# A change to a kernel

A Trainium2 kernel in raw Bass. Each change is traced through the code before it is run; then its result is given, and at the end why.

## The inputs

From the reference program:

~~~python
D_MODEL = 1024
BATCH = 1
SEQ = 512
DEPTH = 1
N_META = 16
D_CONV_GRP = D_MODEL
CONV_WIDTH = 3
CONV_HEADS = 8
SSD_HEADS = 16
SSD_HEAD_DIM = 64
D_SSD = SSD_HEADS * SSD_HEAD_DIM
SSD_GROUPS = 4
D_STATE = 128
SSD_CONV = 4
CHUNK = 128
D_MIX = D_CONV_GRP + D_SSD
SSD_XBC = D_SSD + 2 * SSD_GROUPS * D_STATE
D_IN_PROJ = 3 * D_CONV_GRP + D_SSD + SSD_XBC + SSD_HEADS
N_EXPERTS = 32
TOP_K = 4
D_FF = D_MODEL
SWIGLU_ALPHA = 1.702
SWIGLU_LIMIT = 7.0
MOE_BLOCK = 128
EPS = 1e-5
kernel_name = "hymba_conv_ssd_moe_layer"
_drawn_inputs = setup_inputs
def setup_inputs(seed: int = 0) -> dict:
    key = jax.random.key(seed)
    ks = jax.random.split(key, 24)
    f32 = jnp.float32
    nrm = lambda k, shp, s: jax.random.normal(k, shp, f32) * s
    dt = jnp.exp(jax.random.uniform(ks[9], (DEPTH, SSD_HEADS), f32)
                 * (jnp.log(0.1) - jnp.log(0.001)) + jnp.log(0.001))
    return {
        "x": nrm(ks[0], (BATCH, SEQ, D_MODEL), 1.0),
        "meta_tokens": nrm(ks[1], (N_META, D_MODEL), 1.0),
        "norm_mix_w": 1.0 + nrm(ks[2], (DEPTH, D_MODEL), 0.02),
        "w_in": nrm(ks[3], (DEPTH, D_MODEL, D_IN_PROJ), D_MODEL ** -0.5),
        "conv_short_w": nrm(ks[4], (DEPTH, CONV_WIDTH, D_CONV_GRP), CONV_WIDTH ** -0.5),
        "conv_norm_w": 1.0 + nrm(ks[5], (DEPTH, D_CONV_GRP), 0.02),
        "ssd_conv_w": nrm(ks[6], (DEPTH, SSD_CONV, SSD_XBC), SSD_CONV ** -0.5),
        "ssd_conv_b": nrm(ks[7], (DEPTH, SSD_XBC), 0.01),
        "ssd_dt_bias": dt + jnp.log(-jnp.expm1(-dt)),
        "ssd_a_log": jnp.log(jax.random.uniform(ks[8], (DEPTH, SSD_HEADS), f32, 1.0, 16.0)),
        "ssd_d": 1.0 + nrm(ks[10], (DEPTH, SSD_HEADS), 0.1),
        "ssd_norm_w": 1.0 + nrm(ks[11], (DEPTH, D_SSD), 0.02),
        "w_out": nrm(ks[12], (DEPTH, D_MIX, D_MODEL), D_MIX ** -0.5),
        "norm_ffn_w": 1.0 + nrm(ks[13], (DEPTH, D_MODEL), 0.02),
        "router_w": nrm(ks[14], (DEPTH, D_MODEL, N_EXPERTS), D_MODEL ** -0.5),
        "router_b": nrm(ks[15], (DEPTH, N_EXPERTS), 0.01),
        "w_gate_up": nrm(ks[16], (DEPTH, N_EXPERTS, D_MODEL, 2 * D_FF), D_MODEL ** -0.5),
        "b_gate_up": nrm(ks[17], (DEPTH, N_EXPERTS, 2 * D_FF), 0.01),
        "w_down": nrm(ks[18], (DEPTH, N_EXPERTS, D_FF, D_MODEL), D_FF ** -0.5),
        "b_down": nrm(ks[19], (DEPTH, N_EXPERTS, D_MODEL), 0.01),
        "norm_final_w": 1.0 + nrm(ks[20], (D_MODEL,), 0.02),
    }
def setup_inputs(seed=0):
    import zlib
    import numpy as np
    out = dict(_drawn_inputs(seed))
    spreads = {}
    factors = {'b_gate_up': 8.0, 'b_down': 8.0, 'norm_final_w': 2.946}
    for name, (base, spread) in spreads.items():
        noise = np.random.default_rng([zlib.crc32(name.encode()), seed]).standard_normal(out[name].shape)
        drawn = base * np.exp(spread * noise) if base else spread * noise
        out[name] = __import__('jax').numpy.asarray(drawn.astype(out[name].dtype))
    for name, factor in factors.items():
        out[name] = (out[name] * factor).astype(out[name].dtype)
    return out
~~~

## The kernel

This version passes the check below. Parts that the changes do not touch are left out, as marked.

~~~python
from contextlib import ExitStack
import numpy as np
import concourse.bass as bass
from concourse import mybir
F32 = mybir.dt.float32
F32R = mybir.dt.float32r
BF16 = mybir.dt.bfloat16
I32 = mybir.dt.int32
U32 = mybir.dt.uint32
ALU = mybir.AluOpType
ACT = mybir.ActivationFunctionType
AX_X = mybir.AxisListType.X
ds = bass.ds
P = 128
D = 1024
KC = D // P
META = 16
SEQ = 512
LEN = META + SEQ
TT = SEQ // P
# ... lines 21 to 23 left out
XBC_TILES = 16
EXPERTS, TOPK = 32, 4
EPS = 1e-5
ALPHA, LIMIT = 1.702, 7.0
BLOCK = 96
BLOCKS_MAX = -(-SEQ // BLOCK)
CAPACITY = BLOCKS_MAX * BLOCK
LIST = 2 * EXPERTS
# ... lines 32 to 35 left out
LANES, LANE = 4, 32
GRANULES = BLOCK // LANE
QUARTER = D // LANES
FF_LANE = D // LANES
FF_BLOCKS = FF_LANE // LANE
SLOTS = 6
HALF = LEN // 2
CHALF = (SEQ + 4) // 2
# ... lines 44 to 50 stand in the diff
class Steps:
    def __init__(self, eng, sem):
        self.eng, self.sem, self.before, self.n = eng, sem, 0, 0
    def done(self, ins):
        ins.then_inc(self.sem, 1)
        self.n += 1
    def settled(self):
        self.eng.wait_ge(self.sem, self.before + self.n)
    def enter(self, i, per):
        self.start, self.per = self.before + self.n, per
        self.before, self.n = i * per + self.start, 0
    def leave(self, times):
        assert self.n == self.per, (self.n, self.per)
        self.before, self.n = self.start + self.per * times, 0
def build(nc, xT_d, xrow_d, par_d, wdt_d, win_d, wout_d, rows_d, rw_d, rb_d, moe_d, bgu_d, bd_d, out_d):
    ctx = ExitStack()
    with ctx:
        def sem(name):
            return ctx.enter_context(nc.semaphore(name))
# ... lines 70 to 77 left out
        late_a = sb("reg_a", [P, XBC_TILES * LEN])
# ... lines 79 to 95 left out
        def view(region, at, *shape):
            n = int(np.prod(shape))
            v = region[:, at:at + n]
            if len(shape) == 2:
                v = v.rearrange("p (a b) -> p a b", a=shape[0])
            if len(shape) == 3:
                v = v.rearrange("p (a b c) -> p a b c", a=shape[0], b=shape[1])
            return v
# ... lines 104 to 129 left out
        pad_tile = view(reg_cs, LEN * (KC + 4), EXPERTS * CAPACITY * 2 // P).bitcast(I32)
        h2 = view(late_a, 0, TT, D)
        w_ffn, w_fin = view(reg_k, 0, D), view(reg_k, D, D)
        x_res = view(reg_x, 0, 2, D)
# ... lines 134 to 140 stand in the diff
        flag = view(late_a, 4928, EXPERTS, BLOCKS_MAX - 1)
        cum = view(late_a, 5120, EXPERTS * (BLOCKS_MAX - 1))
        hit = view(late_a, 5312, EXPERTS * (BLOCKS_MAX - 1))
        hit2 = view(late_a, 5504, EXPERTS * (BLOCKS_MAX - 1))
        gm = view(late_a, 5696, TT, EXPERTS)
# ... lines 146 to 149 left out
        xT = view(moe_f, 1792, KC, BLOCK)
# ... lines 151 to 157 left out
        par = sb("par", [P, PAR_W])
        wdt = view(reg_x, 0, KC * LANE)
        dtk = sb("dtk", [P, 3 * (P + LANE)])
        eps_col = sb("eps_col", [P, 1])
        dec = sb("dec", [P, HEADS])
        ident = sb("ident", [P, P])
        ones = sb("ones", [P, P])
        mask = sb("mask", [P, P])
        lt_bf = sb("lt_bf", [P, P], BF16)
        ones_bf = sb("ones_bf", [P, P], BF16)
        m_bf = sb("m_bf", [P, TT * EXPERTS], BF16)
        rw = sb("rw", [P, KC * EXPERTS])
        rb = sb("rb", [P, EXPERTS])
        iota_e = sb("iota_e", [P, EXPERTS])
        iota_cap = sb("iota_cap", [P, EXPERTS])
# ... lines 173 to 176 left out
        top = sb("top", [P, 8])
        top_i = sb("top_i", [P, 8], U32)
        top_f = sb("top_f", [P, 8])
        gates = sb("gates", [P, TT * TOPK])
        small = sb("small", [P, 8])
        cnt = sb("cnt", [P, EXPERTS])
# ... lines 183 to 187 left out
        blocks = sb("blocks", [P, 2 * LIST + 6], I32)
        idx_raw = sb("idx_raw", [P, GRANULES * 2], I32)
        idx_next = sb("idx_next", [P, GRANULES * 2], I32)
        idx_kept = [sb(f"idx_kept{n}", [P, GRANULES * 2], I32) for n in range(2)]
        idx_now = sb("idx_now", [P, GRANULES * 2], I32)
        lane_off = sb("lane_off", [P, GRANULES * 2], I32)
        bank = ctx.enter_context(nc.psum_tensor("bank", [P, 8, 512], F32))
        xT_in = [sem(f"xT_in{n}") for n in range(4)]
        par_in, rows_in, router_in = sem("par_in"), sem("rows_in"), sem("router_in")
# ... lines 197 to 212 left out
        tok_done, meta_done, meta_x, meta_b = sem("tok_done"), sem("meta_done"), sem("meta_x"), sem("meta_b")
        chunk_ready, arg_ready, score_exp, e_ready = (
            sem("chunk_ready"), sem("arg_ready"), sem("score_exp"), sem("e_ready"))
# ... lines 216 to 218 left out
        yc_ready = sem("yc_ready")
        yz_ready, group_done, ys_ready = sem("yz_ready"), sem("group_done"), sem("ys_ready")
        x_res_in, out_done, h2_ready, h2_ss, n2_ready, n2_out = (
# ... lines 222 to 227 stand in the diff
            sem("rank_done"), sem("pos_ready"), sem("table_out"), sem("list_ready"), sem("list_out"), sem("list_in"))
        idx_in, idx_moved, x_in, xT_ready, lane_ready = (
            sem("idx_in"), sem("idx_moved"), sem("x_in"), sem("xT_ready"), sem("lane_ready"))
# ... lines 231 to 235 left out
        bd_in, gm_ready, gmT_done, gmT_ready, bias_done = (
            sem("bd_in"), sem("gm_ready"), sem("gmT_done"), sem("gmT_ready"), sem("bias_done"))
        yk_in, o_sum, o_ms, o_ready, out_out = (
            [[sem(f"yk_in{n}_{hf}") for n in range(TT)] for hf in range(2)], sem("o_sum"), sem("o_ms"), sem("o_ready"), sem("out_out"))
        diag_ready, part_done = sem("diag_ready"), sem("part_done")
        sp_passed, pool_passed = sem("sp_passed"), sem("pool_passed")
        dve_steps, act_steps, pool_steps = sem("dve_steps"), sem("act_steps"), sem("pool_steps")
# ... lines 243 to 260 left out
        def col(name, at, n=1):
            return par[:, ds(PAR[name] + at, n)]
# ... lines 263 to 266 left out
        def _(sp):
# ... lines 268 to 276 left out
            def hold(sem, value):
                sp.wait_ge(sem, value)
                sp.sem_inc(sp_passed, 1)
# ... lines 280 to 307 left out
            def wout(r, s):
                sp.dma_start(slot(s)[:, 0:2 * D], wout_d[r]).then_inc(w_in[s], 16)
# ... lines 310 to 318 left out
            for r in (6, 7):
                sp.wait_ge(wout_used, r - 5)
# ... lines 321 to 324 left out
            for m in range(TT):
                sp.wait_ge(n2_ready, m + 1)
                sp.dma_start(n2_d[m * P:(m + 1) * P, :], n2b[:, m % 2, :]).then_inc(n2_out[m % 2], 16)
                if m + 2 < TT:
                    sp.dma_start(x_res[:, m % 2, :], xrow_d[(m + 2) * P:(m + 3) * P, :]).then_inc(x_res_in[m % 2], 16)
                if m == 2:
                    for n in range(8):
                        sp.wait_ge(wout_used, 4 + n + 1)
                        if n < 2:
                            wout(n, n)
                        else:
                            q = n % SLOTS
# ... lines 337 to 343 stand in the diff
            sp.dma_start(b_down[0:EXPERTS, :], bd_d).then_inc(bd_in, 16)
            sp.wait_ge(list_ready, 1)
            sp.dma_start(list_d, more_i[0:EXPERTS, 0:2]).then_inc(list_out, 16)
            sp.wait_ge(list_out, 16)
            sp.dma_start(blocks[0:1, 2 * EXPERTS:2 * LIST],
                         list_d.rearrange("(o q) t -> o (q t)", o=1)).then_inc(list_in, 16)
# ... lines 350 to 368 left out
            sp.wait_ge(list_in, 16)
            n_blocks = sp.value_load(blocks[0:1, 2 * LIST + 4:2 * LIST + 5], min_val=EXPERTS, max_val=LIST - 1)
# ... lines 371 to 387 left out
        def _(pool):
# ... lines 389 to 398 left out
            g.affine_select(out=ident[:, :], in_=ident[:, :], compare_op=ALU.not_equal, fill=1.0, base=0,
                            pattern=[[-1, P]], channel_multiplier=1).then_inc(consts, 1)
            g.affine_select(out=mask[:, :], in_=mask[:, :], compare_op=ALU.is_ge, fill=0.0, base=0,
                            pattern=[[1, P]], channel_multiplier=-1).then_inc(consts, 1)
            g.affine_select(out=lt_bf[:, :], in_=ones_bf[:, :], compare_op=ALU.is_gt, fill=0.0, base=0,
                            pattern=[[1, P]], channel_multiplier=-1).then_inc(consts, 1)
            for t, pattern, base in ((iota_e, [[1, EXPERTS]], 0), (iota_cap, [[CAPACITY, EXPERTS]], 0),
                                     (blk_base, [[CAPACITY, EXPERTS], [BLOCK, BLOCKS_MAX - 1]], BLOCK),
                                     (blk_expert, [[1, EXPERTS], [0, BLOCKS_MAX - 1]], 0)):
                g.iota(t[:, :], pattern=pattern, base=base, channel_multiplier=0,
                       allow_small_or_imprecise_dtypes=True).then_inc(consts, 1)
            g.iota(qcol[:, :], pattern=[[1, 1]], base=1, channel_multiplier=1,
                   allow_small_or_imprecise_dtypes=True).then_inc(consts, 1)
            v3 = val[:, :].rearrange("p (m k t) -> p m k t", m=TT, k=TOPK)
            g.iota(v3[:, :, :, 0], pattern=[[P * LANES, TT], [0, TOPK]], base=0, channel_multiplier=LANES).then_inc(consts, 1)
            g.iota(v3[:, :, :, 1], pattern=[[P * LANES, TT], [SEQ * LANES, TOPK]], base=0, channel_multiplier=LANES).then_inc(consts, 1)
            b2 = blocks[:, 0:2 * EXPERTS].rearrange("p (e t) -> p e t", t=2)
            g.iota(b2[:, :, 0], pattern=[[CAPACITY, EXPERTS]], base=0, channel_multiplier=0).then_inc(consts, 1)
            g.iota(b2[:, :, 1], pattern=[[1, EXPERTS]], base=0, channel_multiplier=0).then_inc(consts, 1)
            pool.dma_start(table_d.rearrange("(p r) t -> p (r t)", p=P), pad_tile).then_inc(table_filled, 16)
            def hold(*waits):
                for sem, value in waits:
                    pool.wait_ge(sem, value)
                pool.sem_inc(pool_passed, 1)
            pool.wait_ge(xbc_ready, XBC_TILES)
            g.tensor_copy(chunk, xbc[:, :, META:META + P]).then_inc(chunk_ready, 1)
# ... lines 425 to 435 stand in the diff
                    c = m * TOPK + k
                    g.indirect_dma_start(out=table_d, out_offset=bass.IndirectOffsetOnAxis(ap=pos_i[:, c:c + 1], axis=0),
                                         in_=val[:, 2 * c:2 * c + 2], in_offset=None).then_inc(table_out, 16)
            steps.settled()
            pool.wait_ge(table_out, 16 * TT * TOPK)
# ... lines 441 to 444 left out
            def list_rows(base):
                for l in range(LANES):
                    pool.dma_start(idx_raw[l * LANE:(l + 1) * LANE, :],
                                   table_d[ds(base, BLOCK), :].rearrange("(r g) t -> r (g t)", g=GRANULES)).then_inc(idx_in, 16)
            def lane_rows():
                return g.tensor_tensor(idx_next[:, :], idx_raw[:, :], lane_off[:, :], ALU.add)
            def gather():
                for n in range(GRANULES):
                    g.indirect_dma_start(out=xg[:, n, :], out_offset=None, in_=n2_parts,
                                         in_offset=bass.IndirectOffsetOnAxis(
                                             ap=idx_next[:, 2 * n:2 * n + 1].bitcast(U32), axis=0),
                                         bounds_check=SEQ * LANES - 1, oob_is_err=False).then_inc(x_in, 16)
            def scatter():
                for n in range(GRANULES):
                    g.indirect_dma_start(out=yk_parts, in_=y_sb[:, n, :], in_offset=None,
                                         out_offset=bass.IndirectOffsetOnAxis(
                                             ap=idx_now[:, 2 * n + 1:2 * n + 2].bitcast(U32), axis=0),
                                         bounds_check=TOPK * SEQ * LANES - 1, oob_is_err=False).then_inc(y_out, 16)
# ... lines 463 to 493 stand in the diff
                gather()
                base = pool.value_load(blocks[0:1, ds(2 * j + 8, 1)], min_val=0, max_val=EXPERTS * CAPACITY - BLOCK)
# ... lines 496 to 512 stand in the diff
        def _(act):
            steps = Steps(act, act_steps)
            a = nc.scalar
            act.wait_ge(eps_ready, 1)
            steps.done(a.activation(small[:, 7:8], eps_col[:, :], ACT.Sqrt))
# ... lines 518 to 521 left out
            act.sem_inc(free_a, 1)
            act.sem_inc(free_b, 1)
            a.activation(t1.rearrange("p (h l) -> p h l", h=2), bank[:, 0:2, 0:HALF], ACT.Sqrt, scale=1.0 / D,
                         bias=eps_col[:, 0:1]).then_inc(rs_root, 1)
            def split(n, done, s, t, here=None):
# ... lines 527 to 530 left out
                a.copy(w_hi[:, n % 2, :], slot(s)[:, t * KC * P:(t + 1) * KC * P]).then_inc(wh_ready, 1)
            split(0, None, 0, 0, 16)
            split(1, None, 1, 0, 16)
            for c in range(KC):
                act.wait_ge(norm_ready, c + 1)
                a.copy(n_hi[:, c, :], nT[:, c, :]).then_inc(nh_ready, 1)
# ... lines 537 to 548 left out
            def gated(i, t):
                act.wait_ge(conv_ready, i * A_TILES + t + 1)
                a.activation(xbc[:, ds(i * A_TILES + t, 1), :].rearrange("p o l -> p (o l)"), conv_acc[:, 0:LEN],
                             ACT.Silu).then_inc(xbc_ready, 1)
# ... lines 553 to 573 left out
            with act.Fori(0, TT) as i:
# ... lines 575 to 604 left out
                for t in range(2):
                    act.wait_ge(free[t], freed(4))
                    a.activation(sqb[:, t, 0:SEQ], sqb[:, t, 0:SEQ], ACT.Sqrt).then_inc(rs_root, 1)
            def group_root(g):
                act.wait_ge(rs_raw, g + 1)
                rt = (sq_odd if g % 2 else sqb)[:, 0, 0:SEQ]
                a.activation(rt, rt, ACT.Sqrt).then_inc(rs_root, 1)
# ... lines 612 to 633 left out
            def root(m):
                act.wait_ge(h2_ready, m + 1)
                a.activation(junk, h2[:, m, :], ACT.Square, accum_out=small[:, m:m + 1]).then_inc(h2_ss, 1)
                act.wait_ge(rs_raw, GROUPS + 1 + m)
# ... lines 638 to 646 stand in the diff
            root(0)
            root(1)
            route(0)
# ... lines 650 to 657 stand in the diff
            n_blocks = act.value_load(blocks[0:1, 2 * LIST + 4:2 * LIST + 5], min_val=EXPERTS, max_val=LIST - 1)
            act.sem_inc(y_ready, 1)
# ... lines 660 to 662 left out
            def evict(j):
# ... lines 664 to 666 left out
                a.copy(y_sb.rearrange("p g x -> p (g x)"), y[:, 0:GRANULES * QUARTER]).then_inc(y_ready, 1)
# ... lines 668 to 672 left out
            a.activation(small[:, 7:8], ones[:, 0:1], ACT.Sqrt).then_inc(rs_root, 1)
            for m in range(TT):
                act.wait_ge(o_sum, m + 1)
                a.activation(junk, o_sb[m], ACT.Square, accum_out=small[:, m:m + 1]).then_inc(h2_ss, 1)
                act.wait_ge(o_ms, m + 1)
                a.activation(small[:, m:m + 1], small[:, m:m + 1], ACT.Sqrt).then_inc(rs_root, 1)
        @block.vector
        def _(dve):
# ... lines 681 to 683 left out
            def rooted(base=None):
                roots[0] += 1
                dve.wait_ge(rs_root, roots[0] if base is None else base)
            v.memset(eps_col[:, :], EPS).then_inc(eps_ready, 1)
# ... lines 688 to 725 left out
            steps.done(v.tensor_scalar(dt_raw_t, bank[:, 4, 0:P + META], col("dt_bias", 0), None, ALU.add))
# ... lines 727 to 783 left out
            def chunk_step(i):
# ... lines 785 to 838 left out
                    ins = v.scalar_tensor_tensor(y_ssd[:, t, ds(i * P, P)], chunk[:, t, :], col("ssd_d", t),
                                                 bank[:, 4 + t // 4, (t % 4) * P:(t % 4 + 1) * P], ALU.mult, ALU.add)
# ... lines 841 to 844 left out
                v.tensor_tensor(state.rearrange("p h d -> p (h d)"), state.rearrange("p h d -> p (h d)"),
                                bank[:, 6:8, :].rearrange("p a b -> p (a b)"), ALU.add).then_inc(state_ready, 1)
# ... lines 847 to 862 left out
            def group_norm(g):
                sq = sq_odd if g % 2 else sqb
                dve.wait_ge(group_done, g + 1)
                v.tensor_scalar(sq[:, 0, 0:SEQ], bank[:, 6 + g % 2, :], 1.0 / 256, EPS, ALU.mult, ALU.add
                                ).then_inc(rs_raw, 1)
                rooted()
                steps.done(v.reciprocal(sq[:, 0, 0:SEQ], sq[:, 0, 0:SEQ]))
                steps.settled()
# ... lines 871 to 876 stand in the diff
                    group_norm(0)
                if k == 6:
# ... lines 879 to 882 left out
                    s, t = Z_AT[k + 2]
                    split(k + 2, WT_C + k + 3, s, t)
# ... lines 885 to 925 stand in the diff
                gm = gates[:, m * TOPK:(m + 1) * TOPK]
# ... lines 927 to 934 stand in the diff
                pm = pos_f[:, m * TOPK:(m + 1) * TOPK]
                steps.done(v.tensor_reduce(pm, picked, AX_X, ALU.add))
# ... lines 937 to 954 stand in the diff
            steps.done(ins)
            steps.settled()
            flags = flag.rearrange("p e b -> p (e b)")
            steps.done(v.memset(hit, 1.0))
            steps.settled()
# ... lines 960 to 971 left out
            for k in range(TOPK):
                for m in range(TT):
                    c = m * TOPK + k
                    if k == 0:
                        ins = v.tensor_scalar(gm[:, m, :], onehot[:, c, :], gates[:, c:c + 1], None, ALU.mult)
                    else:
                        ins = v.scalar_tensor_tensor(gm[:, m, :], onehot[:, c, :], gates[:, c:c + 1], gm[:, m, :],
                                                     ALU.mult, ALU.add)
                steps.done(ins)
# ... lines 981 to 987 stand in the diff
            dve.sem_inc(act_ready, 1)
# ... lines 989 to 995 stand in the diff
            with dve.Fori(0, n_blocks) as j:
                e = dve.value_load(blocks[0:1, ds(2 * j + 1, 1)], min_val=0, max_val=EXPERTS - 1)
# ... lines 998 to 1003 left out
                v.transpose(glu.rearrange("p b (g r) -> p g b r", g=GRANULES), gate).then_inc(gate_raw, 1)
                v.transpose(up.rearrange("p b (g r) -> p g b r", g=GRANULES), lin).then_inc(gu_free, 1)
# ... lines 1006 to 1022 left out
            dve.wait_ge(act_ready, n_blocks + 1)
# ... lines 1024 to 1051 left out
        def _(pe):
            mm = nc.tensor.matmul
# ... lines 1054 to 1217 left out
            for r in range(4):
# ... lines 1219 to 1221 left out
                ins.then_inc(wout_used, 1)
                if r == 0:
                    group_squares(3)
            for r in range(4, 8):
# ... lines 1226 to 1253 stand in the diff
                    n2_transposes(0)
# ... lines 1255 to 1260 stand in the diff
                r = LAST_TILE[n]
                if r < 2:
# ... lines 1263 to 1293 stand in the diff
                    opens = first and g * width % 512 == 0
                    for l in range(LANES):
                        ins = mm(out[l * LANE:(l + 1) * LANE, g * width:(g + 1) * width],
                                 x[:, at, g * LANE:(g + 1) * LANE], w[:, l * width:(l + 1) * width],
# ... lines 1298 to 1301 left out
            def gate_up(j, apart=False, skipped=1):
                pe.wait_ge(xT_ready, j + 1)
                pe.wait_ge(gu_free, j + 1)
                for q in range(GU):
# ... lines 1306 to 1309 left out
                    lanes(0, 2 * FF_LANE, xT, q, extra[q] if apart and q < 2 else slot(q), q == 0, q == GU - 1).then_inc(gu_used, 1)
            def down(j):
                pe.wait_ge(act_ready, j + 2)
                pe.wait_ge(y_ready, j + 1)
                for q in range(GU, PIECES):
                    piece_here(j, q)
                    for u in range(2):
# ... lines 1317 to 1325 stand in the diff
                down(j - 1)
            down(n_blocks - 1)
            pe.wait_ge(gmT_ready, 1)
            pe.wait_ge(bd_in, 16)
            for m in range(TT):
                b = PART_BANK[m]
                if m == TT - 1:
                    pe.wait_ge(y_ready, n_blocks + 1)
# ... lines 1334 to 1344 left out
def kernel(**inputs):
# ... lines 1346 to 1352 left out
    def columns(x):
        return x.reshape(-1, P).T
    x = a["x"].reshape(SEQ, D)
    tokens = np.concatenate([a["meta_tokens"], x], axis=0)
    par = np.zeros((P, PAR_W), np.float32)
    par[:, PAR["norm_mix"]:][:, :8] = columns(a["norm_mix_w"][0])
    par[:, PAR["conv_short"]:][:, :24] = a["conv_short_w"][0].reshape(3, KC, P).transpose(2, 1, 0).reshape(P, 24)
    par[:, PAR["conv_norm"]:][:, :8] = columns(a["conv_norm_w"][0])
    par[:, PAR["ssd_conv"]:][:, :64] = a["ssd_conv_w"][0].reshape(4, XBC_TILES, P).transpose(2, 1, 0).reshape(P, 64)
# ... lines 1362 to 1367 stand in the diff
    w_in = a["w_in"][0]
    c_b, c_c, c_x, z, xbc = 0, D, 2 * D, 3 * D, 4 * D
    pairs = [(xbc + P * n, xbc + P * (n + 2)) for n in range(XBC_TILES) if n % 4 < 2]
# ... lines 1371 to 1398 left out
~~~

## The check

Each version is built for the chip and then run in the instruction-level simulator with its race detector on. The run must end, and the outputs must be finite and agree with the reference within bounds. A version can fail by a data race, a semaphore race, a deadlock, NaN or inf, wrong values, a read of memory that it has not written, or a refusal by the build. The simulator fills memory that was never written with NaN and refuses most reads of bytes that still belong to an earlier tile.

## Change 1, to the kernel above

~~~diff
--- before.py
+++ after.py
@@ -44,7 +44,8 @@
 PAR = {}
 _n = 0
 for _name, _w in (("norm_mix", 8), ("conv_short", 24), ("conv_norm", 8), ("ssd_conv", 64), ("ssd_bias", 16),
-                  ("ssd_d", 8), ("ssd_norm", 8), ("dt_bias", 1), ("a_log", 1)):
+                  ("ssd_d", 8), ("ssd_norm", 8), ("dt_bias", 1), ("a_log", 1), ("norm_ffn", 8),
+                  ("norm_lanes", 8)):
     PAR[_name] = _n
     _n += _w
 PAR_W = _n
@@ -134,7 +135,15 @@
         n2b = view(reg_b, 0, 2, D)
         n2T = view(reg_v, 0, KC, P)
         junk = view(late_a, 5824, D)
-        onehot = view(late_a, 4096, TT * TOPK, EXPERTS)
+        onehot = view(late_a, 4096, TT * TOPK * EXPERTS // 2).bitcast(BF16).rearrange("p (a b) -> p a b", a=TT * TOPK)
+        slot_iota = view(late_a, 7360, BLOCK)
+        chosen = view(late_a, 7456, TT, BLOCK)
+        lane_sums = view(late_a, 7840, P)
+        stack = view(late_a, 7968, EXPERTS)
+        own = view(late_a, 8000, TT)
+        x_first = view(late_a, 5824, D)
+        def turned_out(hf):
+            return x_first[0:BLOCK, :].rearrange("p (b l r) -> p l b r", b=KC, l=LANES)[:, 2 * hf:2 * hf + 2]
         posb = view(late_a, 4608, TT, EXPERTS)
         picked = view(late_a, 4736, TOPK, EXPERTS)
         logit = view(late_a, 4864, EXPERTS)
@@ -222,6 +231,10 @@
             [sem("x_res_in0"), sem("x_res_in1")], sem("out_done"), sem("h2_ready"), sem("h2_ss"), sem("n2_ready"),
             [sem("n2_out0"), sem("n2_out1")])
         wout_used = sem("wout_used")
+        counted, rw_ready, lanes_done, part_ready, h2_in_rest, hot_ready, mb_ready, chosen_ready, first_done, slot_iota_ready = (
+            sem("counted"), sem("rw_ready"), sem("lanes_done"), sem("part_ready"), sem("h2_in_rest"), sem("hot_ready"), sem("mb_ready"),
+            sem("chosen_ready"), sem("first_done"), sem("slot_iota_ready"))
+        first_kept, first_turned, stack_ready, xT_half = [sem("first_kept0"), sem("first_kept1")], sem("first_turned"), sem("stack_ready"), sem("xT_half")
         n2T_done, n2T_ready, logit_done, top_ready, gate_e, m_ready = (
             sem("n2T_done"), sem("n2T_ready"), sem("logit_done"), sem("top_ready"), sem("gate_e"), sem("m_ready"))
         rank_done, pos_ready, table_out, list_ready, list_out, list_in = (
@@ -337,7 +350,7 @@
                             sp.dma_start(slot(q), moe_d[0, q]).then_inc(w_in[q], 16)
             for m in range(2):
                 sp.wait_ge(n2_out[m], 16 * TT // 2)
-            sp.wait_ge(n2T_done, TT)
+            sp.wait_ge(h2_ready, TT)
             for q in range(2):
                 sp.dma_start(extra[q][:, :], moe_d[1, q]).then_inc(extra_in[q], 16)
             sp.dma_start(bias, bgu_d).then_inc(bias_in, 16)
@@ -425,11 +438,15 @@
             with pool.Fori(1, TT) as i:
                 hold((state_ready, i + 1))
                 g.tensor_copy(chunk, xbc[:, :, ds(i * P + META, P)]).then_inc(chunk_ready, 1)
+            pool.wait_ge(chunk_ready, TT)
+            pool.wait_ge(tok_done, 2)
+            g.iota(slot_iota, pattern=[[1, BLOCK]], base=0, channel_multiplier=0,
+                   allow_small_or_imprecise_dtypes=True).then_inc(slot_iota_ready, 1)
             pool.wait_ge(table_filled, 16)
             pool.wait_ge(consts, 12)
             for m in range(TT):
                 if m == TT - 1:
-                    pool.wait_ge(out_done, TT)
+                    pool.wait_ge(wout_used, 12)
                     steps.done(g.memset(xg, 0.0))
                 pool.wait_ge(pos_ready, m + 1)
                 for k in range(TOPK):
@@ -463,31 +480,33 @@
             def move_rows(to, of):
                 g.tensor_copy(to[:, :], of[:, :]).then_inc(idx_moved, 1)
             mid1, mid2 = idx_kept
-            list_rows(0)
+            list_rows(CAPACITY)
             pool.wait_ge(lane_ready, LANES)
             pool.wait_ge(idx_in, 16 * LANES)
             lane_rows().then_inc(idx_moved, 1)
             pool.wait_ge(idx_moved, 1)
             gather()
-            move_rows(idx_now, idx_next)
+            move_rows(mid1, idx_next)
+            list_rows(0)
+            pool.wait_ge(idx_in, 2 * 16 * LANES)
+            g.tensor_tensor(idx_now[:, :], idx_raw[:, :], lane_off[:, :], ALU.add).then_inc(idx_moved, 1)
             pool.wait_ge(list_in, 16)
             n_blocks = pool.value_load(blocks[0:1, 2 * LIST + 4:2 * LIST + 5], min_val=EXPERTS, max_val=LIST - 1)
-            for b in range(1, 3):
-                list_rows(b * CAPACITY)
-                pool.wait_ge(idx_in, (b + 1) * 16 * LANES)
-                pool.wait_ge(x_in, b * 16 * GRANULES)
-                pool.wait_ge(idx_moved, 2 * b)
-                lane_rows().then_inc(idx_moved, 1)
-                pool.wait_ge(idx_moved, 2 * b + 1)
-                pool.wait_ge(xT_ready, b)
-                gather()
-                move_rows((mid1, mid2)[b - 1], idx_next)
+            pool.wait_ge(idx_moved, 3)
+            list_rows(2 * CAPACITY)
+            pool.wait_ge(idx_in, 3 * 16 * LANES)
+            pool.wait_ge(x_in, 16 * GRANULES)
+            lane_rows().then_inc(idx_moved, 1)
+            pool.wait_ge(idx_moved, 4)
             list_rows(3 * CAPACITY)
-            pool.wait_ge(x_in, 3 * 16 * GRANULES)
-            pool.wait_ge(idx_moved, 6)
+            pool.wait_ge(xT_ready, 2)
+            gather()
+            move_rows(mid2, idx_next)
+            pool.wait_ge(x_in, 2 * 16 * GRANULES)
+            pool.wait_ge(idx_moved, 5)
             pool.wait_ge(idx_in, 4 * 16 * LANES)
             lane_rows().then_inc(idx_moved, 1)
-            pool.wait_ge(idx_moved, 7)
+            pool.wait_ge(idx_moved, 6)
             pool.sem_inc(y_room, 1)
             with pool.Fori(0, n_blocks - 1) as j:
                 hold((xT_ready, j + 3))
@@ -496,17 +515,17 @@
                 list_rows(base)
                 hold((y_ready, j + 2))
                 scatter()
-                hold((idx_in, j * (16 * LANES) + 80 * LANES), (x_in, j * (16 * GRANULES) + 64 * GRANULES),
+                hold((idx_in, j * (16 * LANES) + 80 * LANES), (x_in, j * (16 * GRANULES) + 48 * GRANULES),
                      (y_out, j * (16 * GRANULES) + 16 * GRANULES))
                 pool.sem_inc(y_room, 1)
                 move_rows(idx_now, mid1)
+                hold((idx_moved, j * 4 + 7))
+                move_rows(mid1, mid2)
                 hold((idx_moved, j * 4 + 8))
-                move_rows(mid1, mid2)
+                move_rows(mid2, idx_next)
                 hold((idx_moved, j * 4 + 9))
-                move_rows(mid2, idx_next)
+                lane_rows().then_inc(idx_moved, 1)
                 hold((idx_moved, j * 4 + 10))
-                lane_rows().then_inc(idx_moved, 1)
-                hold((idx_moved, j * 4 + 11))
             hold((y_ready, n_blocks + 1))
             scatter()
         @block.scalar
@@ -638,9 +657,13 @@
                 a.activation(small[:, m:m + 1], small[:, m:m + 1], ACT.Sqrt).then_inc(rs_root, 1)
             def route(m):
                 act.wait_ge(n2T_done, m + 1)
+                act.wait_ge(lanes_done, m)
+                n = 1 if m == TT - 1 else 2
+                a.copy(n2T.rearrange("p c t -> p (c t)")[:, 0:n * 512],
+                       bank[:, 2 * m:2 * m + n, :].rearrange("p a b -> p (a b)")).then_inc(n2T_ready, 1)
+                act.wait_ge(lanes_done, m + 1)
                 act.wait_ge(logit_done, m)
-                a.copy(n2T.rearrange("p c t -> p (c t)"),
-                       bank[:, 2 * m:2 * m + 2, :].rearrange("p a b -> p (a b)")).then_inc(n2T_ready, 1)
+                a.copy(lane_sums, bank[:, 2 * m, 0:P]).then_inc(part_ready, 1)
                 act.wait_ge(top_ready, m + 1)
                 a.activation(gates[:, m * TOPK:(m + 1) * TOPK], top[:, 0:TOPK], ACT.Exp, bias=small[:, 4:5],
                              accum_out=small[:, 5:6]).then_inc(gate_e, 1)
@@ -650,8 +673,12 @@
             root(2)
             route(1)
             route(2)
+            steps.done(a.activation(small[:, 7:8], eps_col[:, :], ACT.Sqrt))
             root(3)
             route(3)
+            act.wait_ge(first_done, 1)
+            act.wait_ge(h2_ss, TT)
+            a.copy(turned_out(0), bank[0:BLOCK, 0, :].rearrange("p (l b r) -> p l b r", l=2, b=KC)).then_inc(first_kept[0], 1)
             act.wait_ge(gmT_done, 1)
             a.copy(gT[0:EXPERTS].rearrange("p m t -> p (m t)"), bank[0:EXPERTS, 5, :]).then_inc(gmT_ready, 1)
             act.wait_ge(list_in, 16)
@@ -871,6 +898,18 @@
                 for t in range(2):
                     v.scalar_tensor_tensor(y_ssd[:, 2 * g + t, :], y_ssd[:, 2 * g + t, :], col("ssd_norm", 2 * g + t),
                                            sq[:, 0, 0:SEQ], ALU.mult, ALU.mult).then_inc(ys_ready, 1)
+            dve.wait_ge(router_in, 32)
+            r3 = rw[:, :].rearrange("p (c e) -> p c e", c=KC)
+            v.tensor_tensor(r3, r3, col("norm_ffn", 0, KC).unsqueeze(2).to_broadcast([P, KC, EXPERTS]), ALU.mult
+                            ).then_inc(rw_ready, 1)
+            dve.wait_ge(slot_iota_ready, 1)
+            steps.done(v.tensor_tensor(stack, ident[:, 0:EXPERTS], ident[:, EXPERTS:2 * EXPERTS], ALU.add))
+            for n in (2, 3):
+                steps.settled()
+                ins = v.tensor_tensor(stack, stack, ident[:, n * EXPERTS:(n + 1) * EXPERTS], ALU.add)
+                if n == 2:
+                    steps.done(ins)
+            ins.then_inc(stack_ready, 1)
             dve.wait_ge(y_free, TT)
             for k in range(KC):
                 if k == 4:
@@ -885,41 +924,50 @@
             group_norm(2)
             group_norm(3)
             def residual(m):
-                dve.wait_ge(out_done, m + 1)
+                if m < TT - 1:
+                    dve.wait_ge(out_done, m + 1)
+                else:
+                    dve.wait_ge(wout_used, 12)
                 dve.wait_ge(x_res_in[m % 2], 16 * (m // 2 + 1))
                 v.tensor_tensor(h2[:, m, :], x_res[:, m % 2, :], bank[:, 2 * m:2 * m + 2, :].rearrange("p a b -> p (a b)"),
                                 ALU.add).then_inc(h2_ready, 1)
+            def root_mean(m):
                 dve.wait_ge(h2_ss, m + 1)
                 v.tensor_scalar(small[:, m:m + 1], small[:, m:m + 1], 1.0 / D, EPS, ALU.mult, ALU.add).then_inc(rs_raw, 1)
                 rooted()
                 steps.done(v.reciprocal(small[:, m:m + 1], small[:, m:m + 1]))
                 steps.settled()
+            def scaled(m):
                 dve.wait_ge(rows_in, 16)
                 if m >= 2:
                     dve.wait_ge(n2_out[m % 2], 16)
-                    dve.wait_ge(n2T_done, m - 1)
                 v.scalar_tensor_tensor(n2b[:, m % 2, :], h2[:, m, :], small[:, m:m + 1], w_ffn, ALU.mult, ALU.mult
                                        ).then_inc(n2_ready, 1)
             def choose(m):
                 dve.wait_ge(logit_done, m + 1)
                 dve.wait_ge(router_in, 32)
-                steps.done(v.tensor_tensor(logit, bank[:, 2 * m, 0:EXPERTS], rb[:, :], ALU.add))
+                steps.done(v.scalar_tensor_tensor(logit, bank[:, 2 * m + 1, 0:EXPERTS], small[:, m:m + 1], rb[:, :],
+                                                  ALU.mult, ALU.add))
                 steps.settled()
                 steps.done(v.max(top[:, :], logit))
                 steps.settled()
+                steps.done(v.max_index(top_i[:, :], top[:, :], logit))
+                steps.settled()
+                steps.done(v.tensor_copy(top_f[:, :], top_i[:, :]))
+                steps.settled()
+                for k in range(TOPK):
+                    v.tensor_scalar(onehot[:, m * TOPK + k, :], iota_e[:, :], top_f[:, k:k + 1], None, ALU.is_equal
+                                    ).then_inc(hot_ready, 1)
                 v.tensor_scalar(small[:, 4:5], top[:, 0:1], -1.0, None, ALU.mult).then_inc(top_ready, 1)
-                steps.done(v.max_index(top_i[:, :], top[:, :], logit))
-                steps.settled()
-                steps.done(v.tensor_copy(top_f[:, :], top_i[:, :]))
-                steps.settled()
-                for k in range(TOPK):
-                    ins = v.tensor_scalar(onehot[:, m * TOPK + k, :], iota_e[:, :], top_f[:, k:k + 1], None, ALU.is_equal)
-                steps.done(ins)
-                steps.settled()
+                dve.wait_ge(hot_ready, (m + 1) * TOPK)
                 steps.done(v.tensor_reduce(logit, onehot[:, m * TOPK:(m + 1) * TOPK, :].rearrange("p k e -> p e k"),
                                            AX_X, ALU.add))
                 steps.settled()
-                v.tensor_copy(m_bf[:, m * EXPERTS:(m + 1) * EXPERTS], logit).then_inc(m_ready, 1)
+                if m < TT - 1:
+                    v.tensor_copy(m_bf[:, m * EXPERTS:(m + 1) * EXPERTS], logit).then_inc(mb_ready, 1)
+                steps.done(v.tensor_tensor(own[:, m:m + 1], logit[:, 0:1], small[:, m:m + 1], ALU.mult))
+                steps.settled()
+            def gated(m):
                 dve.wait_ge(gate_e, m + 1)
                 steps.done(v.reciprocal(small[:, 6:7], small[:, 5:6]))
                 steps.settled()
@@ -927,8 +975,10 @@
                 steps.done(v.tensor_scalar(gm, gm, small[:, 6:7], None, ALU.mult))
             def place(m):
                 dve.wait_ge(rank_done, m + 1)
-                steps.done(v.tensor_tensor(posb[:, m, :], bank[:, 2 * m + 1, 0:EXPERTS], iota_cap[:, :], ALU.add))
-                steps.settled()
+                steps.done(v.tensor_tensor(posb[:, m, :], bank[:, 2 * m + 1, EXPERTS:2 * EXPERTS], iota_cap[:, :], ALU.add))
+                steps.settled()
+                v.tensor_scalar(chosen[:, m, :], slot_iota, posb[:, m, 0:1], own[:, m:m + 1], ALU.is_equal, ALU.mult
+                                ).then_inc(chosen_ready, 1)
                 steps.done(v.tensor_tensor(picked, onehot[:, m * TOPK:(m + 1) * TOPK, :],
                                            posb[:, m, :].unsqueeze(1).to_broadcast([P, TOPK, EXPERTS]), ALU.mult))
                 steps.settled()
@@ -937,18 +987,42 @@
                 steps.settled()
                 v.tensor_copy(pos_i[:, m * TOPK:(m + 1) * TOPK], pm).then_inc(pos_ready, 1)
             residual(0)
+            root_mean(0)
+            scaled(0)
             residual(1)
+            root_mean(1)
+            scaled(1)
             choose(0)
+            gated(0)
             residual(2)
+            root_mean(2)
             place(0)
+            scaled(2)
             choose(1)
+            gated(1)
             place(1)
             choose(2)
+            gated(2)
+            residual(3)
             place(2)
-            residual(3)
+            root_mean(3)
+            dve.wait_ge(n2T_done, TT)
+            dve.wait_ge(lanes_done, TT - 1)
+            v.tensor_copy(n2T.rearrange("p c t -> p (c t)")[:, 512:], bank[:, 2 * TT - 1, :]).then_inc(h2_in_rest, 1)
             choose(3)
             place(3)
-            steps.done(v.tensor_copy(cnt[:, :], bank[:, 7, EXPERTS:2 * EXPERTS]))
+            scaled(3)
+            dve.wait_ge(first_done, 1)
+            v.tensor_copy(turned_out(1), bank[0:BLOCK, 1, :].rearrange("p (l b r) -> p l b r", l=2, b=KC)).then_inc(first_kept[1], 1)
+            for n in range(2):
+                dve.wait_ge(first_turned, n + 1)
+                v.tensor_tensor(xT[:, 4 * n:4 * n + 4, :], bank[:, 2 + n, 0:4 * BLOCK].rearrange("p (b s) -> p b s", b=4),
+                                col("norm_lanes", 4 * n, 4).unsqueeze(2).to_broadcast([P, 4, BLOCK]), ALU.mult
+                                ).then_inc(xT_half, 1)
+            gated(3)
+            steps.settled()
+            dve.wait_ge(counted, 1)
+            steps.done(v.tensor_copy(cnt[:, :], bank[:, 7, 2 * EXPERTS:3 * EXPERTS]))
             steps.settled()
             for b in range(1, BLOCKS_MAX):
                 ins = v.tensor_scalar(flag[:, :, b - 1], cnt[:, :], float(b * BLOCK), None, ALU.is_gt)
@@ -981,7 +1055,7 @@
                 steps.settled()
             dve.sem_inc(gm_ready, 1)
             def x_transposed(n):
-                dve.wait_ge(x_in, n * (16 * GRANULES))
+                dve.wait_ge(x_in, n * (16 * GRANULES) - 16 * GRANULES)
                 v.transpose(xT.rearrange("p b (g r) -> p g b r", g=GRANULES),
                             xg.rearrange("p g (b r) -> p g b r", r=LANE)).then_inc(xT_ready, 1)
             dve.sem_inc(gu_free, 1)
@@ -989,7 +1063,7 @@
             dve.wait_ge(bias_in, 16)
             up_bias = bias.rearrange("p (n k b) -> p n k b", k=2, b=FF_BLOCKS)[:, :, 1, :]
             v.tensor_scalar(up_bias, up_bias, 1.0, None, ALU.add).then_inc(bias_ready, 1)
-            x_transposed(1)
+            dve.sem_inc(xT_ready, 1)
             dve.wait_ge(bias_ready, 1)
             dve.wait_ge(list_in, 16)
             n_blocks = dve.value_load(blocks[0:1, 2 * LIST + 4:2 * LIST + 5], min_val=EXPERTS, max_val=LIST - 1)
@@ -1226,28 +1300,46 @@
                 wout_here(r)
             pe.wait_ge(ys_ready, 2 * GROUPS)
             def n2_transposes(m):
-                pe.wait_ge(n2_ready, m + 1)
+                pe.wait_ge(h2_ready, m + 1)
                 for c in range(KC):
                     ins = nc.tensor.transpose(bank[:, 2 * m + c // 4, (c % 4) * P:(c % 4 + 1) * P],
-                                              n2b[:, m % 2, c * P:(c + 1) * P], ident[:, :])
+                                              h2[:, m, c * P:(c + 1) * P], ident[:, :])
                 ins.then_inc(n2T_done, 1)
+            def logit_parts(m):
+                pe.wait_ge(n2T_ready, m + 1)
+                if m == TT - 1:
+                    pe.wait_ge(h2_in_rest, 1)
+                pe.wait_ge(rw_ready, 1)
+                for u in range(2):
+                    for l in range(LANES):
+                        c = 2 * l + u
+                        ins = mm(bank[l * LANE:(l + 1) * LANE, 2 * m, 0:P], rw[:, c * EXPERTS:(c + 1) * EXPERTS], n2T[:, c, :],
+                                 start=u == 0, stop=u == 1, skip_group_check=True)
+                ins.then_inc(lanes_done, 1)
             def logits(m):
-                pe.wait_ge(n2T_ready, m + 1)
-                pe.wait_ge(router_in, 32)
-                for c in range(KC):
-                    ins = mm(bank[:, 2 * m, 0:EXPERTS], n2T[:, c, :], rw[:, c * EXPERTS:(c + 1) * EXPERTS],
-                             start=c == 0, stop=c == KC - 1)
-                ins.then_inc(logit_done, 1)
+                pe.wait_ge(part_ready, m + 1)
+                pe.wait_ge(stack_ready, 1)
+                mm(bank[:, 2 * m + 1, 0:EXPERTS], lane_sums, stack, start=True, stop=True).then_inc(logit_done, 1)
             def rank(m):
-                pe.wait_ge(m_ready, m + 1)
-                for n in range(m + 1):
-                    ins = mm(bank[:, 2 * m + 1, 0:EXPERTS], (lt_bf if n == m else ones_bf)[:, :],
-                             m_bf[:, n * EXPERTS:(n + 1) * EXPERTS], start=n == 0, stop=n == m)
-                if m == TT - 1:
-                    for n in range(TT):
-                        ins = mm(bank[:, 2 * m + 1, EXPERTS:2 * EXPERTS], ones_bf[:, :],
-                                 m_bf[:, n * EXPERTS:(n + 1) * EXPERTS], start=n == 0, stop=n == m)
+                for n in range(m):
+                    pe.wait_ge(mb_ready, n + 1)
+                    mm(bank[:, 2 * m + 1, EXPERTS:2 * EXPERTS], ones_bf[:, :], m_bf[:, n * EXPERTS:(n + 1) * EXPERTS],
+                       start=n == 0, stop=False)
+                pe.wait_ge(hot_ready, (m + 1) * TOPK)
+                for k in range(TOPK):
+                    ins = mm(bank[:, 2 * m + 1, EXPERTS:2 * EXPERTS], lt_bf[:, :], onehot[:, m * TOPK + k, :],
+                             start=m == 0 and k == 0, stop=k == TOPK - 1)
                 ins.then_inc(rank_done, 1)
+            def counts():
+                out = bank[:, 2 * TT - 1, 2 * EXPERTS:3 * EXPERTS]
+                for n in range(TT - 1):
+                    mm(out, ones_bf[:, :], m_bf[:, n * EXPERTS:(n + 1) * EXPERTS], start=n == 0, stop=False)
+                for k in range(TOPK):
+                    ins = mm(out, ones_bf[:, :], onehot[:, (TT - 1) * TOPK + k, :], start=False, stop=k == TOPK - 1)
+                ins.then_inc(counted, 1)
+            def pick_first(m, hf):
+                pe.wait_ge(chosen_ready, m + 1)
+                return mm(bank[0:BLOCK, hf, :], chosen[:, m, :], h2[:, m, hf * 512:(hf + 1) * 512], start=m == 0, stop=m == TT - 1)
             pe.wait_ge(consts, 12)
             for m in range(3):
                 if m == 2:
@@ -1255,6 +1347,8 @@
                 for r in range(4, 8):
                     ins = out_proj(r, m, WOUT_SLOT[r], False, r == 7)
                     if m == 2 and r == 4:
+                        logit_parts(0)
+                    if m == 2 and r == 5:
                         logits(0)
                 ins.then_inc(out_done, 1)
             def last_tile(n):
@@ -1263,31 +1357,41 @@
                     pe.wait_ge(w_in[r], 16 * HELD[r])
                 out_proj(r, 3, r if r < 2 else WOUT_SLOT[r], n == 0, n == 7).then_inc(wout_used, 1)
             last_tile(0)
+            last_tile(1)
             rank(0)
-            last_tile(1)
             n2_transposes(1)
             last_tile(2)
+            logit_parts(1)
+            last_tile(3)
             logits(1)
-            last_tile(3)
-            rank(1)
             n2_transposes(2)
             last_tile(4)
+            logit_parts(2)
+            rank(1)
+            last_tile(5)
             logits(2)
-            last_tile(5)
             last_tile(6)
+            last_tile(7)
             rank(2)
-            last_tile(7)
-            pe.wait_ge(wout_used, 12)
-            pe.sem_inc(out_done, 1)
+            pick_first(0, 0)
             n2_transposes(3)
+            pick_first(0, 1)
+            logit_parts(3)
+            pick_first(1, 0)
             logits(3)
+            pick_first(1, 1)
+            pick_first(2, 0)
+            pick_first(2, 1)
             rank(3)
-            pe.wait_ge(gm_ready, 1)
-            for m in range(TT):
-                ins = nc.tensor.transpose(bank[0:EXPERTS, 5, m * P:(m + 1) * P], gm[:, m, :], ident[:, :])
-            ins.then_inc(gmT_done, 1)
-            pe.wait_ge(list_in, 16)
-            n_blocks = pe.value_load(blocks[0:1, 2 * LIST + 4:2 * LIST + 5], min_val=EXPERTS, max_val=LIST - 1)
+            pick_first(3, 0)
+            pick_first(3, 1).then_inc(first_done, 1)
+            counts()
+            for n in range(2):
+                pe.wait_ge(first_kept[n], 1)
+            for b in range(KC):
+                ins = nc.tensor.transpose(bank[:, 2 + b // 4, (b % 4) * BLOCK:(b % 4 + 1) * BLOCK], x_first[0:BLOCK, b * P:(b + 1) * P], ident[0:BLOCK, 0:BLOCK])
+                if b % 4 == 3:
+                    ins.then_inc(first_turned, 1)
             def lanes(first_bank, width, x, at, w, first, last):
                 out = bank[:, first_bank:first_bank - (-GRANULES * width // 512), :].rearrange("p a b -> p (a b)")
                 for g in range(GRANULES):
@@ -1317,9 +1421,17 @@
                         b = 2 * (q - GU) + u
                         ins = lanes(4, QUARTER, act_t, b, slot(q)[:, u * D:(u + 1) * D], b == 0, b == FF_BLOCKS - 1)
                     ins.then_inc(dn_used, 1)
+            pe.wait_ge(xT_half, 2)
             gate_up(0, skipped=0)
             pe.sem_inc(dn_used, 2 * DN)
+            pe.wait_ge(gm_ready, 1)
+            for m in range(TT):
+                ins = nc.tensor.transpose(bank[0:EXPERTS, 5, m * P:(m + 1) * P], gm[:, m, :], ident[:, :])
+            ins.then_inc(gmT_done, 1)
+            pe.wait_ge(list_in, 16)
+            n_blocks = pe.value_load(blocks[0:1, 2 * LIST + 4:2 * LIST + 5], min_val=EXPERTS, max_val=LIST - 1)
             gate_up(1, apart=True)
+            pe.wait_ge(gmT_ready, 1)
             down(0)
             with pe.Fori(2, n_blocks) as j:
                 gate_up(j)
@@ -1362,6 +1474,8 @@
     par[:, PAR["ssd_bias"]:][:, :16] = columns(a["ssd_conv_b"][0])
     par[:, PAR["ssd_d"]:][:, :8] = columns(np.repeat(a["ssd_d"][0], HD))
     par[:, PAR["ssd_norm"]:][:, :8] = columns(a["ssd_norm_w"][0])
+    par[:, PAR["norm_ffn"]:][:, :8] = columns(a["norm_ffn_w"][0])
+    par[:, PAR["norm_lanes"]:][:, :8] = a["norm_ffn_w"][0].reshape(LANES, KC, LANE).transpose(0, 2, 1).reshape(P, KC)
     for l in range(LANES):
         par[l * LANE:l * LANE + HEADS, PAR["dt_bias"]] = a["ssd_dt_bias"][0]
         par[l * LANE:l * LANE + HEADS, PAR["a_log"]] = a["ssd_a_log"][0]
~~~

### Trace

1. Hunks in order.
- PAR gains `norm_ffn` and `norm_lanes`, 8 columns each.
- `onehot` becomes BF16. New late_a views are `slot_iota`, `chosen`, `lane_sums`, `stack`, `own` and `x_first` (aliasing `junk`).
- New semaphores are declared.
- SP's wait for `extra` moves from `n2T_done` to `h2_ready`.
- Pool gets an iota into `slot_iota`, an earlier `xg` memset, and a reordered gather pipeline in which block 0 is no longer gathered.
- ACT gets split copies, `lane_sums` and `turned_out(0)`.
- DVE gets scaled `rw`, `stack`, reordered routing, `chosen`, and `xT` built from banks 2 and 3.
- PE transposes `h2` rather than `n2b`, and gains logits by lanes, `pick_first`, `counts` and first-block transposes. The gm transposes move after `gate_up(0)`.
- The host fills the two new parameters.

2. Space and aliasing. `late_a` has 16*528 = 8448 columns and the last new view ends at 8004. `onehot` takes 256 columns from 4096, ending before `posb` at 4608. `x_first` covers `junk`. ACT's copy follows `wait_ge(h2_ss, TT)`. DVE's half follows `first_done`, which needs `chosen_ready` 4, and `own` 3 needs root 3, itself after the last Square. `slot_iota` overwrites part of the old xbc area, and `pool.wait_ge(chunk_ready, TT)` settles the last chunk copy. `stack` waits for `slot_iota_ready`. These aliases are ordered.

3. Does the pool count still close? Rows of CAPACITY: `idx_in` 64, `idx_moved` 1, gather, mid1 copy (2). Rows 0: `idx_in` 128, `idx_now` (3). Rows 2C: 192, `lane_rows` (4). Then rows 3C, gather after `xT_ready` 2, mid2 copy (5), and `lane_rows` (6). At j=0, `idx_in` 80*4 = 320 is five lists and `x_in` 48*GRANULES is three gathers. The moves give 7, 8, 9, 10, matching the holds; the next trip starts at 10 and reaches 14. The last trip follows the same formula. `x_transposed(n)` subtracts one gather, consistent with block 0 arriving another way.

4. Can the routing deadlock? `scaled(2)` needs `rank_done` 1, and PE issues `rank(0)` after `last_tile(1)`. SP then sees `n2_ready` 3 and issues the late wout loads for `last_tile(6)` and `(7)`. `logit_parts(2)` needs route(2), which follows `top_ready` 2 from `choose(1)`, whose logits are already issued. `residual(3)` waits for `wout_used` 12, which PE reaches before `rank(2)`. `scaled(3)` precedes the `first_done` wait. No cycle appears in the printed lines.

5. Are logits right? For lane l and u, c = 2*l+u, so eight chunks land in four 32-partition groups, two accumulated in each. `stack` has a 1 where p % 32 == e, so `lane_sums`ᵀ times `stack` sums the groups. The row factor `small[:, m:m+1]` and the `rw` scaling by `norm_ffn` reproduce the normalised product. The Trainium skill's PSUM page keeps clearing per bank and quadrant, so the four opening matmuls do not disturb each other.

6. Can PE write a bank that DVE is reading? `rank(m)` opens with `pe.wait_ge(mb_ready, n + 1)` for n < m and writes columns 32:64 of bank 2m+1, while `choose(m)` reads columns 0:32. For m=1, `logit_parts(2)` sits in between and, through route(1)'s `top_ready`, follows that read. For m=2, only `last_tile(6)` and `(7)` lie between. For m=3, `pick_first(1,1)`, `(2,0)` and `(2,1)` lie between, needing `chosen_ready` 3, set before `choose(3)`. Nothing printed orders the m=2 and m=3 early matmuls after those reads. The bytes are disjoint but the bank is shared, which the skill's PSUM page forbids at one instant. Overlap needs DVE to be late by the length of several matmuls: possible, not certain.

7. `counts()` writes bank 7 after `pick_first(3, …)` has waited for `chosen_ready` 4, hence after `place(3)` read its ranks. `gate_up(0)` waits for `xT_half` 2, and the transposes wait for both `first_kept`. `down(0)` waits for `gmT_ready` before reusing bank 5. These close.

8. Which slot sits in which column of block 0? `place` makes `chosen[t, s]` nonzero only where `slot_iota[s]` equals `posb[t, 0]`. The iota pattern is `[[1, BLOCK]]`, so column s is 0 to 95 in order. `pick_first` gives row s = list slot s, the transposes keep column s, and `xT[:, 4 * n:4 * n + 4, :]` receives columns s unpermuted. The feature order is right: d = l*256 + b*32 + r goes through `turned_out` to partition l*32+r of block b, and `norm_lanes` matches.

9. What does the scatter expect? `list_rows(0)` uses `rearrange("(r g) t -> r (g t)", g=GRANULES)` with GRANULES = 3, so row r, granule n holds list slot 3r+n. `scatter` sends `y_sb[:, n, :]` by `idx_now[:, 2 * n + 1]`, that is slot 3r+n. The matmul takes `x[:, at, g * LANE:(g + 1) * LANE]`, so row r of granule g comes from xT column 32g+r. In gathered blocks that column was loaded from `idx_next[:, 2 * n]`, slot 3r+n, and agrees. In the new first block it is slot 32g+r.

10. Numbers: r=1, g=0 computes slot 1 but scatters to slot 3's destination. r=0, g=1 computes slot 32 but scatters to slot 1's. Equality needs 3r+g = 32g+r, so 2r = 31g: only slots 0 and 95. Does a later permutation undo it? The printed transposes of `gate` and `lin` keep g and r, and `y_sb` is copied granule by granule. The printed path contains no compensation.

11. Weighing. Expert 0 averages 512*4/32 = 64 tokens, and nearly all receive another token's expert output, or the bias-only result of an empty slot. That is finite and occurs on every schedule. The bank-sharing suspicion of step 6 depends on timing or on bank-level strictness. The forecast is finite but wrong outputs for tokens routed to expert 0.

Verdict before the run: it gives wrong values (chance of passing: 7 in 100).

### Result

The version failed with a data race.

~~~text
PsumBankConflict: PSUM bank conflict (core 0): DVE READ(bank) and the earlier PE WRITE(bank) both use PSUM bank 5, partitions 0-31, and nothing orders them: the earlier instruction is PE instruction #2444 and engine DVE is only synchronized with PE instructions through #2434.
Prior Instruction I-4448 :  PE Matmult wait:S[mb_ready]>=2 out=[dt.float32@bank_set+2592:[[4096, 128], [1, 32]]] in=[dt.bfloat16@m_bf_set+32:[[128, 128], [1, 32]], dt.bfloat16@ones_bf_set:[[128, 128], [1, 128]]] start_tensor_calc=False stop_tensor_calc=False tile_size=(128, 128) tile_position=(0, 0) 
Current Instruction I-2376 : DVE TensorScalarPtr wait:S[router_in]>=32 out=[dt.float32@reg_a_set+4864:[[8448, 128], [1, 32]]] in=[dt.float32@bank_set+2560:[[4096, 128], [1, 32]], dt.float32@small_set+2:[[8, 128], [1, 1]], dt.float32@rb_set:[[32, 128], [1, 32]]] op0=AluOpType.mult reverse0=False op1=AluOpType.add reverse1=False apply_transpose=False is_tensor_scalar_addr=False is_scalar_tensor_tensor=True is_tensor_tensor_scan=False negate_second_output=False  update:S[dve_steps]++1
~~~

## Trying a fix

Step 6: PE #2444 is `rank(2)`'s n=1 matmul, admitted by `mb_ready` 2; the DVE read is `choose(2)`'s `logit` input in bank 5. `rank` must await that read; freed `m_ready` can signal it, sparing early matmuls. Step 10's hidden slot order needs `slot_iota` as 3r+g.

~~~diff
--- before.py
+++ after.py
@@ -441,5 +441,5 @@
             pool.wait_ge(chunk_ready, TT)
             pool.wait_ge(tok_done, 2)
-            g.iota(slot_iota, pattern=[[1, BLOCK]], base=0, channel_multiplier=0,
+            g.iota(slot_iota, pattern=[[1, GRANULES], [GRANULES, LANE]], base=0, channel_multiplier=0,
                    allow_small_or_imprecise_dtypes=True).then_inc(slot_iota_ready, 1)
             pool.wait_ge(table_filled, 16)
@@ -950,4 +950,5 @@
                                                   ALU.mult, ALU.add))
                 steps.settled()
+                dve.sem_inc(m_ready, 1)
                 steps.done(v.max(top[:, :], logit))
                 steps.settled()
@@ -1322,4 +1323,5 @@
                 mm(bank[:, 2 * m + 1, 0:EXPERTS], lane_sums, stack, start=True, stop=True).then_inc(logit_done, 1)
             def rank(m):
+                pe.wait_ge(m_ready, m + 1)
                 for n in range(m):
                     pe.wait_ge(mb_ready, n + 1)
~~~

`m_ready` rises only after `steps.settled()` has covered the `logit` read, so every matmul of `rank(2)` and `rank(3)` follows it. `logits(m)` precedes `rank(m)` on PE, so no cycle arises. Column 32g+r of `slot_iota` becomes 3r+g, matching `scatter`. The remaining risk is another hidden fault, such as the earlier write of `xT` into `moe_f`, whose earlier users are partly left out. Chance of passing: 77 in 100.

The patched version passed the check.

The run confirms the two mends together; it tested neither alone, nor the patched version on a chip. The patch cures both faults: the read now precedes every matmul of `rank(2)` and `rank(3)`. It gives up only the freedom of early rank matmuls to run before or during that read; for m=0 and m=1 the wait repeats an order already there. The forecast's doubt about `moe_f` rested on left-out lines; no fault showed.

## Why change 1 failed

By the message's rule, two engines' uses of one bank and partition group need an order, even on disjoint columns. The old kernel kept logits in bank 2m and ranks in 2m+1, behind `m_ready`. Second rule: a column must hold the list slot its scatter names. On a chip, per the Trainium skill's PSUM page, actual overlap raises `PSUM_COLLISION` and mostly corrupts reads.

The trace in hindsight. Step 6 found the exact pair for m=2 and the same gap for m=3, and rightly closed m=1. Its weak part is the discount: "Overlap needs DVE to be late by the length of several matmuls: possible, not certain." The check counts unordered accesses, and step 6 itself had written that nothing printed orders them.

Step 11 then ranked the wrong values first. `rank(2)` runs during routing, long before outputs are compared, so a race there stops the run earlier. Comparing those two places in program order would have given the data race as the forecast.

Steps 8 to 10 describe a second fault, which the code bears out by arithmetic. Its effect was never run, as the race came first. The patched version does not have it: `pattern=[[1, GRANULES], [GRANULES, LANE]]` puts g+3r in column 32g+r.

To carry over. When two results come to share one PSUM bank and partition group, check that every matmul of the second, its first included, is ordered, directly or through other waits, against the other engine's access to the first, and count a missing order as a failure even if overlap looks unlikely.
